# A change to a kernel

A Trainium2 kernel in raw Bass. Each change is traced through the code before it is run; then its result is given, and at the end why.

## The inputs

From the reference program:

~~~python
D_MODEL = 1024
BATCH = 1
SEQ = 256
DEPTH = 2
GRID_W = 64
CTX_LEN = 256
NORM_EPS = 1e-6
N_MOD = 6
HEAD_DIM = 64
N_Q_HEADS = 8
N_KV_HEADS = 2
GROUP = N_Q_HEADS // N_KV_HEADS
ATTN_W = N_Q_HEADS * HEAD_DIM
KV_W = N_KV_HEADS * HEAD_DIM
Q_BLOCK = 128
ROPE_THETA = 10000.0
HYENA_W = D_MODEL // 4
HYENA_SHORT = 3
HYENA_BANDS = 16
HYENA_EMB = 1 + 2 * HYENA_BANDS
HYENA_FFN = 64
HYENA_FAST_DECAY = 0.3
HYENA_SLOW_DECAY = 1.5
HYENA_TARGET = 1e-2
CONF_W = D_MODEL // 4
CONF_K = 31
N_BRANCH = 3
K_OFF = ATTN_W
HY_OFF = K_OFF + 2 * KV_W
CF_OFF = HY_OFF + 3 * HYENA_W
G_OFF = CF_OFF + 2 * CONF_W
IN_W = G_OFF + N_BRANCH * D_MODEL
N_EXPERTS = 16
N_GROUPS = 4
TOPK_GROUPS = 1
TOP_K = 2
EXPERT_FF = D_MODEL // 2
kernel_name = "hybrid_gated_attn_hyena_conformer_moe"
F32 = jnp.float32
~~~

The reference program's inputs, by name, type and shape:

~~~text
x: float32 [1, 256, 1024]
c: float32 [1, 1024]
ctx: float32 [1, 256, 1024]
c_ctx: float32 [1024]
w_mod: float32 [2, 1024, 6144]
b_mod: float32 [2, 6144]
g_norm1: float32 [2, 1024]
g_norm2: float32 [2, 1024]
w_in: float32 [2, 1024, 5120]
q_norm: float32 [2, 64]
k_norm: float32 [2, 64]
hy_short_w: float32 [2, 3, 768]
hy_short_b: float32 [2, 768]
hy_w1: float32 [2, 33, 64]
hy_b1: float32 [2, 64]
hy_w2: float32 [2, 64, 64]
hy_b2: float32 [2, 64]
hy_w3: float32 [2, 64, 512]
hy_freq: float32 [2, 64]
hy_bias: float32 [2, 256]
cf_dw_w: float32 [2, 31, 256]
cf_dw_b: float32 [2, 256]
cf_ln_g: float32 [2, 256]
cf_ln_b: float32 [2, 256]
p_attn: float32 [2, 512, 1024]
p_hyena: float32 [2, 256, 1024]
p_conv: float32 [2, 256, 1024]
w_out: float32 [2, 1024, 1024]
w_router: float32 [1024, 16]
b_router: float32 [16]
w_exp_gate: float32 [2, 16, 1024, 512]
w_exp_up: float32 [2, 16, 1024, 512]
w_exp_down: float32 [2, 16, 512, 1024]
~~~

## The kernel

This version passes the check below. Parts that the changes do not touch are left out, as marked.

~~~python
import math
from contextlib import ExitStack
import numpy as np
import concourse.bass as bass
from concourse import mybir
def shape_constants(seq, hyena_w):
    f = np.float32
    half, quarter = 32, 16
    t = np.arange(seq)
    inv = 10000.0 ** (-np.arange(0, half, 2) / half)
    row, col = (t // 64)[:, None] * inv, (t % 64)[:, None] * inv
    ang = np.concatenate([row, row, col, col], axis=-1).T
# ... lines 13 to 42 left out
def hybrid_backbone(nc, A, out):
    f32, f32r, i32 = mybir.dt.float32, mybir.dt.float32r, mybir.dt.int32
    ALU, ACT, AX = mybir.AluOpType, mybir.ActivationFunctionType, mybir.AxisListType
    MUL, ADD, SUB = ALU.mult, ALU.add, ALU.subtract
    P = 128
    SEQ, D = A["x"].shape[1], A["x"].shape[2]
    DEPTH, NE, FF = A["w_mod"].shape[0], A["w_exp_gate"].shape[1], A["w_exp_gate"].shape[3]
    KT = D // P
    TOK = 2 * SEQ
# ... lines 52 to 58 left out
    PI = 3.1415925
    LAYER_SEMS = (
# ... lines 61 to 72 stand in the diff
        "zr", "vec_in", "fil_in", "fil2_in", "spill",
    )
    units = [("mod", j) for j in range(16)]
    for j in range(8):
        units += [("in", j), ("mod", 16 + j)]
    FIRST_GATE = len(units)
    units += [("gate", 4 + j) for j in range(4)] + [("proj_h", 0)]
    units += [("gate", j) for j in range(4)] + [("proj_a", 0), ("proj_a", 1)]
    units += [("gate", 8 + j) for j in range(4)] + [("proj_c", 0)]
    units += [("out", j) for j in range(4)]
    NU = len(units)
    at = {u: n for n, u in enumerate(units)}
    n_tiles = {"mod": 1, "in": 2, "gate": 2, "proj_h": 8, "proj_a": 4, "proj_c": 8, "out": 2}
    first_tile, total = [], 0
    for kind, _ in units:
        first_tile.append(total)
        total += n_tiles[kind]
    def unit_source(l, n):
        kind, j = units[n]
        if kind == "mod":
            return A["w_mod"][l, :, j * UW:(j + 1) * UW].rearrange("(k p) n -> p k n", p=P)
        if kind in ("in", "gate"):
# ... lines 95 to 98 left out
        if kind == "proj_c":
            return A["p_conv"][l].rearrange("(k p) n -> p k n", p=P)
        if kind == "proj_a":
            return A["p_attn"][l, :, j * 512:(j + 1) * 512].rearrange("(k p) n -> p k n", p=P)
        return A["w_out"][l, :, j * UW:(j + 1) * UW].rearrange("(k p) n -> p k n", p=P)
    def unit_view(buf, n):
        k = {"proj_h": 2, "proj_c": 2, "proj_a": 4}.get(units[n][0], KT)
        return buf[:, :].rearrange("p (k n) -> p k n", k=k)
# ... lines 107 to 113 stand in the diff
        base = [-(-nc.sbuf_base // 64) * 64]
        LIMIT = nc.sbuf_usable_end
        def at_byte(name, shape, dt, off):
            size = 4 * int(np.prod(shape[1:]))
            assert off + size <= LIMIT, (name, off + size - LIMIT)
            return nc.alloc_sbuf_tensor_at(name, shape, dt, offset=off)
# ... lines 120 to 132 left out
        headmean, before = keep("headmean", [P, P]), keep("before", [P, P])
# ... lines 134 to 142 left out
        rsq = keep("rsq", [P, 4, NH])
# ... lines 144 to 148 left out
        R1, R2, R3, R4 = region(16), region(16), region(16), region(16)
        R5, R6, R7, R8 = region(8), region(8), region(8), region(8)
        R9, RK, RV = region(12), region(4), region(2)
        K = 1024
        xT = at_byte("xT", [P, KT, TOK], f32, R7)
        h_hi, h_lo = at_byte("h_hi", [P, KT, TOK], f32r, R1), at_byte("h_lo", [P, KT, TOK], f32r, R2)
# ... lines 155 to 163 left out
        rs = at_byte("rs", [P, TOK], f32, R5 + 6 * K)
        hn = at_byte("hn", [P, 2, TOK], f32, R6)
        hm = at_byte("hm", [P, 2, TOK], f32, R6 + 4 * K)
        feat = at_byte("feat", [33, SEQ], f32, CONV)
        fw1, fw2 = at_byte("fw1", [33, 64], f32, CONV + K), at_byte("fw2", [64, 64], f32, CONV + K + 256)
        fh = at_byte("fh", [64, 2, SEQ], f32, CONV + 2 * K)
# ... lines 170 to 176 stand in the diff
        hs = at_byte("hs", [P, 2, SEQ], f32, R4 + 10 * K)
        hd = at_byte("hd", [P, 2, SEQ], f32, R4 + 12 * K)
        H = at_byte("H", [P, 2, 2, SEQ], f32, R9)
        zraw = at_byte("zraw", [P, 4, TOK], f32, R3)
        zsq = at_byte("zsq", [P, 4, TOK], f32, R3 + 8 * K)
# ... lines 182 to 185 left out
        krs = at_byte("krs", [P, TOK], f32, R6 + 6 * K)
# ... lines 187 to 196 left out
        oh_hi, oh_lo = at_byte("oh_hi", [P, 2, TOK], f32r, R7), at_byte("oh_lo", [P, 2, TOK], f32r, R7 + 4 * K)
        gsig = at_byte("gsig", [P, 2, TOK], f32, R3 + 12 * K)
        probs = at_byte("probs", [P, 3, 512], f32, R9)
        pT = at_byte("pT", [P, 3, 512], f32, R9 + 6 * K)
        oa_hi, oa_lo = at_byte("oa_hi", [P, 4, TOK], f32r, R5), at_byte("oa_lo", [P, 4, TOK], f32r, R6)
        csq = at_byte("csq", [P, 2, TOK], f32, R9)
        crs = at_byte("crs", [P, TOK], f32, R9 + 4 * K)
# ... lines 204 to 207 left out
        wr = at_byte("wr", [P, KT, NE], f32, R9)
# ... lines 209 to 221 left out
        pick = at_byte("pick", [P, 4, P], f32r, R4 + 8 * K)
# ... lines 223 to 238 left out
        bank = [ctx.enter_context(nc.psum_tensor(f"bank{i}", [P, 512], f32)) for i in range(8)]
        x_spill = nc.dram_tensor("x_spill", (P, KT * TOK), f32, kind="Internal").ap()
# ... lines 241 to 244 left out
        def sem(l, name):
            if name in LAYER_SEMS:
                return sems[name]
            if (l, name) not in sems:
                sems[l, name] = ctx.enter_context(nc.semaphore(f"{name}_{l}"))
            return sems[l, name]
        class Program:
            def __init__(self, eng, name):
                self.eng, self.steps, self.count = eng, sem("all", name), 0
# ... lines 254 to 267 left out
        def _(sp):
            def load(l, name, dst, src):
                sp.dma_start(dst, src).then_inc(sem(l, name), 16)
            for name, t in (("c_ident", ident), ("c_ones", ones), ("c_headmean", headmean), ("c_before", before),
                            ("c_iota", iota), ("c_rot", rot), ("c_headsum", headsum), ("c_fold", fold),
                            ("c_first", first), ("c_cos", cosT), ("c_sin", sinT)):
                load("all", "const_in", t[:, :], A[name])
            for l in range(DEPTH):
                def unit(n):
                    if n >= RING:
                        sp.wait_ge(sem(l, "hi"), n - RING + 1)
                        sp.wait_ge(sem(l, "lo"), n - RING + 1)
                    sp.dma_start(unit_view(stage[n % RING], n), unit_source(l, n)).then_inc(sem(l, f"w{n % RING}"), 16)
                T = span(l)
# ... lines 282 to 288 stand in the diff
                        if l == 0:
                            sp.wait_ge(sem("all", "xt_act"), 4)
                            sp.wait_ge(sem("all", "xt_dve"), 4)
                        load(l, "fil2_in", decay[:, :, :], A["c_decay"])
                        load(l, "fil2_in", fwd0[:, :, :, :], A["c_fwd"])
                        load(l, "spill", x_spill, xT[:, :, :].rearrange("p k n -> p (k n)"))
                    if l == 0 and n == at["in", 1]:
                        sp.wait_ge(sem("all", "zeros"), 1)
                        for b in range(NE + 1, NI + 1):
                            load("all", "y_zeroed", y_rows[b * P:(b + 1) * P, :], zero_rows[:, :])
                    if n == at["in", 3]:
                        sp.wait_ge(sem(l, "spill"), 16)
                        sp.wait_ge(sem(l, "h_lo"), KT)
                        load(l, "tab_in", fwd[:, :, :, :], A["c_fwd"])
                        load(l, "tab_in", inv[:, :, :, :], A["c_inv"])
                sp.wait_ge(sem(l, "lo"), NU)
# ... lines 305 to 311 stand in the diff
                    sp.dma_start(estage(j).rearrange("p (k n) -> p k n", k=nr // P), src).then_inc(S(f"ew{j}"), 16)
                def y_out(i):
                    sp.wait_ge(S("e_yev"), i + 1)
                    sp.dma_start(y_rows[bass.ds(i * P, P), :], yrow[:, :]).then_inc(S("y_out"), 16)
# ... lines 316 to 323 left out
                sp.wait_ge(S("rows"), 2 * (T // P))
                sp.wait_ge(S("items_ok"), 1)
# ... lines 326 to 334 left out
                sp.sem_inc(sem("all", "engine_done"), 1)
                sp.wait_ge(sem("all", "layer_done"), l + 1)
            sp.wait_ge(sem("all", "rows_out"), 2 * 16)
        @block.gpsimd
        def _(pool):
            def load(l, name, dst, src):
                pool.dma_start(dst, src).then_inc(sem(l, name), 16)
            for l in range(DEPTH):
                T = span(l)
# ... lines 344 to 357 stand in the diff
                    if t == 0:
# ... lines 359 to 366 left out
                pool.sem_inc(sem("all", "engine_done"), 1)
        @block.scalar
        def _(act):
            a = Program(act, "act_steps")
            def fn(out_, in_, f, **kw):
                return nc.scalar.activation(out_, in_, f, **kw)
            def load(l, name, dst, src):
                act.dma_start(dst, src).then_inc(sem(l, name), 16)
            for l in range(DEPTH):
# ... lines 376 to 379 left out
                def split(n):
                    act.wait_ge(S(f"w{n % RING}"), 16 * (n // RING + 1))
                    if n >= RING:
                        act.wait_ge(S("zr"), first_tile[n - RING + 1])
                    fn(whi[n % RING][:, :], stage[n % RING][:, :], ACT.Copy).then_inc(S("hi"), 1)
                def tile_ready(m):
                    act.wait_ge(S("zr"), m + 1)
                def z(m):
# ... lines 388 to 394 stand in the diff
                act.wait_ge(sem(l, "vec_zero"), 1)
                rows = [(0, A["b_mod"][l].rearrange("(r p) -> r p", p=P)), (48, A["g_norm1"][l].rearrange("(r p) -> r p", p=P)),
                        (56, A["g_norm2"][l].rearrange("(r p) -> r p", p=P)),
                        (64, A["hy_short_w"][l].rearrange("k (c p) -> (k c) p", p=P)),
                        (82, A["hy_short_b"][l].rearrange("(r p) -> r p", p=P)), (88, A["cf_dw_b"][l].rearrange("(r p) -> r p", p=P)),
                        (90, A["cf_ln_g"][l].rearrange("(r p) -> r p", p=P)), (92, A["cf_ln_b"][l].rearrange("(r p) -> r p", p=P))]
                for r0, src in rows:
                    load(l, "vec_in", vrow1[r0:r0 + src.shape[0], :], src)
# ... lines 403 to 417 left out
                if l == 0:
                    act.wait_ge(sem("all", "c_in"), 32)
                    fn(crow_s[:, :], crow[:, :], ACT.Silu).then_inc(sem("all", "c_silu"), 1)
                    act.wait_ge(sem("all", "cT"), 1)
                    act.wait_ge(sem("all", "cst_zero"), 1)
                    fn(cst[:, :, 0:2], bank[1][:, 0:16].rearrange("p (s k) -> p k s", s=2), ACT.Copy).then_inc(sem("all", "c_hi"), 1)
                    for k in range(0, KT, 2):
                        act.wait_ge(sem("all", "xt"), k + 1)
                        fn(xT[:, k, :], bank[k][:, :], ACT.Copy).then_inc(sem("all", "xt_act"), 1)
                def squares(k0, k1):
                    for k in range(k0, k1):
# ... lines 429 to 432 left out
                        fn(sq[:, k % 2, 0:T], xT[:, k, 0:T], ACT.Square).then_inc(S("n2_sq"), 1)
                split(0)
                split(1)
                for n, (kind, j) in enumerate(units):
# ... lines 437 to 449 left out
                    if n in (0, 1):
                        for k in range(4 * n, 4 * n + 4):
                            if l == 0:
                                act.wait_ge(sem("all", "xt_dve" if k % 2 else "xt_act"), k // 2 + 1)
                            fn(sq1[:, k, :], xT[:, k, :], ACT.Square).then_inc(S("n1_sq"), 1)
# ... lines 455 to 458 left out
                    if 0 <= n - H_SLOT < KT:
                        k = n - H_SLOT
                        act.wait_ge(S("hn"), k + 1)
                        if k >= 2:
                            act.wait_ge(S("h_lo"), k - 1)
                        for s in range(2):
                            c = slice(s * SEQ, (s + 1) * SEQ)
                            fn(hm[:, k % 2, c], hn[:, k % 2, c], ACT.Identity, scale=amp[:, 0, k, s:s + 1],
                               bias=modT[:, 2 * k + s:2 * k + s + 1]).then_inc(S("hm"), 1)
                        act.wait_ge(S("hm"), 2 * (k + 1))
                        fn(h_hi[:, k, :], hm[:, k % 2, :], ACT.Copy).then_inc(S("h_hi"), 1)
                    if kind == "in" and j < 2:
                        for t in range(2):
# ... lines 472 to 475 left out
                            fn(zsq[:, i, 0:T], zraw[:, i, 0:T], ACT.Square).then_inc(S("q_sq"), 1)
# ... lines 477 to 490 stand in the diff
                        act.wait_ge(S(f"zf{m % 2}"), m // 2 + 1)
# ... lines 492 to 500 stand in the diff
                        for t in range(2):
# ... lines 502 to 504 left out
                                act.wait_ge(S("short"), i - 3)
# ... lines 506 to 511 stand in the diff
                    if kind == "in" and j >= 6:
# ... lines 513 to 520 left out
                    if n == at["mod", 23]:
                        for t in range(2):
                            act.wait_ge(S("hy_o"), t + 1)
                            fn(oh_hi[:, t, 0:T], hyo[:, t, 0:T], ACT.Copy).then_inc(S("oh_hi"), 1)
                    i = n - HEAD0
                    if 1 <= i <= NH:
                        act.wait_ge(S("pT"), NF * (i - 1) + 1)
                        if i >= 2:
                            act.wait_ge(S("pv"), i - 1)
                        fn(pT[:, 0, :], bank[5][:, :], ACT.Copy).then_inc(S("pT_act"), 1)
                    if kind == "gate":
                        for t in range(2):
                            tile_ready(m + t)
                            g = 2 * (j % 4) + t
                            if n < at["gate", 0] and j == 4 and t == 0:
                                act.wait_ge(S("glu_ok"), 2)
                                act.wait_ge(S("oh_lo"), 2)
# ... lines 538 to 542 left out
                    if 1 <= i <= NH and NS == 2:
                        act.wait_ge(S("pT"), NF * i)
                        fn(pT[:, 2, :], bank[5][:, :], ACT.Copy).then_inc(S("pT_act"), 1)
                    if 0 <= i < NH:
                        act.wait_ge(S("nmax"), i + 1)
                        if i >= 1:
                            act.wait_ge(S("pT"), NF * i)
                        for c in range(T // P):
                            src = bank[2 + c][:, :] if c < 2 else bank[4][:, (c - 2) * 256:(c - 1) * 256]
                            dst = probs[:, c, :] if c < 2 else probs[:, 2, (c - 2) * 256:(c - 1) * 256]
                            ins = fn(dst, src, ACT.Exp, bias=small[:, 4 + c:5 + c], scale=rsq[:, c, i:i + 1],
                                     accum_out=small[:, 8 + c:9 + c])
                            ins.then_inc(S("exp"), 1)
                    if 1 <= i <= NH:
                        if i % 2 == 0:
                            act.wait_ge(S("pv"), i)
                            fn(oa_hi[:, i // 2 - 1, 0:T], bank[7][:, 0:T], ACT.Copy).then_inc(S("oa_hi"), 1)
                    if n == at["gate", 8]:
# ... lines 561 to 566 stand in the diff
                            fn(co[:, t, 0:T], conv[:, t, 0:T], ACT.Silu, scale=vec[:, 90 + t:91 + t],
                               bias=vec[:, 92 + t:93 + t]).then_inc(S("cf_o"), 1)
                            act.wait_ge(S("cf_o"), t + 1)
                            fn(oc_hi[:, t, 0:T], co[:, t, 0:T], ACT.Copy).then_inc(S("oc_hi"), 1)
                    if kind == "proj_c":
# ... lines 572 to 575 left out
                act.wait_ge(S("mean_sq"), 5)
                fn(rs[:, 0:T], rs[:, 0:T], ACT.Sqrt).then_inc(S("root"), 1)
                for k in range(KT):
                    act.wait_ge(S("hn"), KT + k + 1)
# ... lines 580 to 591 left out
                act.wait_ge(S("hi"), NU)
                act.wait_ge(S("zr"), total)
                act.sem_inc(S("e_hi"), EW)
                act.sem_inc(S("y_out"), 16)
                def esplit(i, j):
                    act.wait_ge(S(f"ew{j}"), (i + 1) * 16)
                    act.wait_ge(S("e_used"), i * EW + j + 1)
                    fn(half_unit(whi, j % EP), estage(j), ACT.Copy).then_inc(S("e_hi"), 1)
                def gathered(i):
                    act.wait_ge(S("e_used"), i * EW - 4 + EP)
# ... lines 602 to 635 left out
                act.sem_inc(sem("all", "engine_done"), 1)
                if l == DEPTH - 1:
                    for t in range(2):
                        act.wait_ge(sem("all", "orow_ok"), 2 * (t + 1))
                        act.dma_start(out[0, t * P:(t + 1) * P, :], orow[:, t, :]).then_inc(sem("all", "rows_out"), 16)
                    act.wait_ge(sem("all", "rows_out"), 32)
        @block.vector
        def _(dve):
            v = Program(dve, "dve_steps")
            V = nc.vector
            def tt(o, x, y, op):
                return V.tensor_tensor(o, x, y, op)
# ... lines 648 to 651 left out
            V.memset(cst[:, :, :].bitcast(f32), 0.0).then_inc(sem("all", "cst_zero"), 1)
            V.memset(zero_rows[:, :], 0.0).then_inc(sem("all", "zeros"), 1)
            v.then(V.memset(glu[:, :, :, :], 0.0))
            dve.wait_ge(sem("all", "const_in"), 11 * 16)
            for l in range(DEPTH):
# ... lines 657 to 661 left out
                def split(n):
                    dve.wait_ge(S("hi"), n + 1)
                    if n >= RING:
                        dve.wait_ge(S("zr"), first_tile[n - RING + 1])
                    tt(wlo[n % RING][:, :], stage[n % RING][:, :], whi[n % RING][:, :].bitcast(f32), SUB).then_inc(S("lo"), 1)
                def tile_ready(m):
                    dve.wait_ge(S("zr"), m + 1)
# ... lines 669 to 672 left out
                def modulation(half):
                    lo_, hi_ = (0, 32) if half == 0 else (32, 96)
                    dve.wait_ge(S("modcol"), 8 if half == 0 else 24)
                    b = vec[:, lo_ // 2:hi_ // 2].unsqueeze(2).to_broadcast([P, (hi_ - lo_) // 2, 2])
                    v.then(tt(modT[:, lo_:hi_].rearrange("p (c s) -> p c s", s=2), bank[7][:, lo_:hi_].rearrange("p (c s) -> p c s", s=2), b, ADD))
                    sc = (16, 64)[half]
                    g = vec[:, 48 + 8 * half:56 + 8 * half].unsqueeze(2).to_broadcast([P, KT, 2])
                    src = modT[:, sc:sc + 16].rearrange("p (k s) -> p k s", s=2)
                    v.then(ts(amp[:, half, :, :], src, 1.0, None, ADD))
                    v.then(tt(amp[:, half, :, :], amp[:, half, :, :], g, MUL))
# ... lines 683 to 685 left out
                def inverse_rms(name, T_, bnk):
                    dve.wait_ge(S(f"{name}_stat"), KT)
                    ts(rs[:, 0:T_], bnk[:, 0:T_], 1.0 / D, EPS, MUL, ADD).then_inc(S("mean_sq"), 1)
                    dve.wait_ge(S("root"), 1 if name == "n1" else 5)
# ... lines 690 to 696 stand in the diff
                def vectors():
                    dve.wait_ge(S("vecT"), 1)
# ... lines 699 to 701 left out
                if l == 0:
                    dve.wait_ge(sem("all", "c_hi"), 1)
                    tt(cst[:, :, 2:4], bank[1][:, 0:16].rearrange("p (s k) -> p k s", s=2), cst[:, :, 0:2].bitcast(f32), SUB).then_inc(sem("all", "c_lo"), 1)
                    for k in range(1, KT, 2):
                        dve.wait_ge(sem("all", "xt"), k + 1)
                        V.tensor_copy(xT[:, k, :], bank[k][:, :]).then_inc(sem("all", "xt_dve"), 1)
# ... lines 708 to 729 left out
                split(0)
                split(1)
# ... lines 732 to 738 stand in the diff
                    if n in (1, 3):
                        sine_argument(n // 2)
                    if n == 5:
                        dve.wait_ge(S("fil2_in"), 32)
# ... lines 743 to 749 stand in the diff
                            v.then(tt(hfil[:, t, :], hfil[:, t, :], hinv[:, :], MUL))
                        v.then(V.memset(hfil[0:1, 0, SEQ:2 * SEQ], 0.0))
                        v.step(tt(hs[:, :, :], hfil[:, :, 0:SEQ], hfil[:, :, SEQ:2 * SEQ], ADD))
# ... lines 753 to 774 stand in the diff
                            dve.wait_ge(S(f"zf{(m + t) % 2}"), (m + t) // 2 + 1)
                            if i == 0:
                                dve.wait_ge(S("h_lo"), KT)
                            ts(q[:, i, 0:T], zraw[:, i, 0:T], vcol(94), None, MUL).then_inc(S("q_g"), 1)
                    if n == Q_SLOT:
                        dve.wait_ge(S("q_stat"), 1)
# ... lines 781 to 786 stand in the diff
                            dve.wait_ge(S("q_rot"), 4)
                            dve.wait_ge(S("q_g"), i + 1)
                            v.then(tt(ropet[:, i % 2, :], bank[2 + i // 2][:, (i % 2) * SEQ:(i % 2 + 1) * SEQ], sinT[:, :], MUL))
                            v.then(tt(q[:, i, 0:SEQ], q[:, i, 0:SEQ], cosT[:, :], MUL))
                            tt(q[:, i, 0:SEQ], q[:, i, 0:SEQ], ropet[:, i % 2, :], ADD).then_inc(S("q_ok"), 1)
# ... lines 792 to 802 stand in the diff
                        v.then(tt(kraw[:, 0:SEQ], kraw[:, 0:SEQ], ropet[:, 0, :], ADD))
                        if l == 0:
                            dve.wait_ge(sem("all", "y_zeroed"), (NI - NE) * 16)
# ... lines 806 to 846 left out
                    if n == at["mod", 23]:
                        for t in range(2):
                            dve.wait_ge(S("y_hy"), t + 1)
                            tt(hyo[:, t, 0:T], bank[5 + t][:, 0:T], zhy[:, t, 0:T], MUL).then_inc(S("hy_o"), 1)
                            dve.wait_ge(S("oh_hi"), t + 1)
                            tt(oh_lo[:, t, 0:T], hyo[:, t, 0:T], oh_hi[:, t, 0:T].bitcast(f32), SUB).then_inc(S("oh_lo"), 1)
                        modulation(1)
                        dve.sem_inc(S("mod_done"), 1)
                    if kind in ("proj_h", "proj_a", "proj_c"):
                        mg = first_tile[at["gate", {"proj_h": 7, "proj_a": 3, "proj_c": 11}[kind]]]
                        for t in range(2):
                            dve.wait_ge(S(f"zf{(mg + t) % 2}"), (mg + t) // 2 + 1)
                        for t in range(n_tiles[kind]):
# ... lines 860 to 863 left out
                            if kind == "proj_h":
                                tt(merged[:, g, 0:T], gates[:, g, 0:T], zt, MUL).then_inc(free, 1)
                                dve.wait_ge(free, (m + t) // 2 + 1)
                                dve.sem_inc(S("mg_h"), 1)
                            else:
# ... lines 869 to 874 stand in the diff
                        if i >= 2:
                            dve.wait_ge(S("pv"), i - 1)
                        V.tensor_copy(pT[:, 1, :], bank[6][:, :]).then_inc(S("pT_dve"), 1)
                    if 0 <= i < NH:
# ... lines 879 to 884 left out
                        stt(small[:, 4:4 + NT], small[:, 0:NT], -1.0, rsq[:, 0:NT, i], MUL, MUL).then_inc(S("nmax"), 1)
                        dve.wait_ge(S("exp"), NT * (i + 1))
                        v.then(V.reciprocal(small[:, 12:12 + NT], small[:, 8:8 + NT]))
                        for c in range(NT):
                            p_ = probs[:, c, :] if c < 2 else probs[:, 2, (c - 2) * 256:(c - 1) * 256]
                            ts(p_, p_, small[:, 12 + c:13 + c], None, MUL).then_inc(S("probs"), 1)
# ... lines 891 to 897 stand in the diff
                        if taps_done == 31:
                            dve.sem_inc(S("conv_ok"), 1)
                    if n == at["gate", 8]:
# ... lines 901 to 903 left out
                    if n == at["gate", 9]:
                        dve.wait_ge(S("cf_var"), 1)
                        ts(crs[:, 0:T], bank[6][:, 0:T], 1.0 / 256, EPS, MUL, ADD).then_inc(S("mean_sq"), 1)
                        dve.wait_ge(S("root"), 4)
                        v.then(V.reciprocal(crs[:, 0:T], crs[:, 0:T]))
                        for t in range(2):
                            tt(conv[:, t, 0:T], conv[:, t, 0:T], crs[:, 0:T], MUL).then_inc(S("cf_n"), 1)
                    if n == at["gate", 10]:
                        for t in range(2):
# ... lines 913 to 919 stand in the diff
                            for s in range(NS):
                                c = slice(s * SEQ, (s + 1) * SEQ)
                                ins = stt(xT[:, k, c], z(m + t)[:, c], shift(2, k, s), xT[:, k, c], MUL, ADD)
# ... lines 923 to 926 left out
                for k in range(KT):
                    if k >= 2:
                        dve.wait_ge(S("h2"), NS * (k - 1))
                    tt(hn[:, k % 2, 0:T], xT[:, k, 0:T], rs[:, 0:T], MUL).then_inc(S("hn"), 1)
                W = NT * NE
                dve.wait_ge(sem("all", "b_in"), 16)
# ... lines 933 to 983 left out
                dve.wait_ge(S("places"), 1)
# ... lines 985 to 999 left out
                ts(items_i[0:1, NI:NI + 1], end[0:1, NE - 1:NE], -1.0, None, ADD).then_inc(S("items_ok"), 1)
# ... lines 1001 to 1015 left out
                dve.wait_ge(S("lo"), NU)
                dve.wait_ge(S("zr"), total)
                dve.sem_inc(S("e_lo"), EW)
                def esplit(i, j):
                    dve.wait_ge(S("e_hi"), i * EW + j + 1 + EW)
                    dve.wait_ge(S("e_used"), i * EW + j + 1)
                    tt(half_unit(wlo, j % EP), estage(j), half_unit(whi, j % EP).bitcast(f32), SUB).then_inc(S("e_lo"), 1)
                def picks(i, col):
# ... lines 1024 to 1031 stand in the diff
                    dve.wait_ge(S("e_used"), i * EW - 4 + EP)
                    V.tensor_copy(xg_lo[:, 4 * c:4 * c + 4, :].rearrange("p k n -> p (k n)"), bank[4 + c][:, :]).then_inc(S("xg_lo"), 1)
                def item(i, more):
# ... lines 1035 to 1039 left out
                    dve.wait_ge(S("e_used"), i * EW + 8 + EP)
# ... lines 1041 to 1044 left out
                    tt(a_lo[:, :, :].rearrange("p k n -> p (k n)"), bank[0][:, :], a_hi[:, :, :].rearrange("p k n -> p (k n)").bitcast(f32), SUB).then_inc(S("a_lo"), 1)
# ... lines 1046 to 1053 left out
                dve.wait_ge(S("items_ok"), 1)
# ... lines 1055 to 1063 left out
                dve.sem_inc(S("rows_ok"), 1)
                for t in range(NT):
# ... lines 1066 to 1073 left out
                    for k in range(KT):
# ... lines 1075 to 1077 left out
                        stt(xT[:, k, c_], bank[b][:, (k % 4) * P:(k % 4 + 1) * P], shift(5, k, s), xT[:, k, c_], MUL, ADD).then_inc(S("x_moe"), 1)
                dve.wait_ge(S("x_moe"), NT * KT)
                dve.sem_inc(S("moe_x"), 1)
                if l < DEPTH - 1:
                    dve.wait_ge(sem("all", "engine_done"), 4 * (l + 1))
                    dve.sem_clear(range(numbers[0], numbers[-1] + 1)).then_inc(sem("all", "layer_done"), 1)
                else:
                    for t in range(2):
                        for c in range(2):
                            dve.wait_ge(sem("all", "oT"), 2 * t + c + 1)
                            V.tensor_copy(orow[:, t, c * 512:(c + 1) * 512], bank[2 * t + c][:, :]).then_inc(sem("all", "orow_ok"), 1)
                    dve.sem_inc(sem("all", "layer_done"), 1)
        @block.tensor
        def _(pe):
# ... lines 1092 to 1094 left out
            pe.wait_ge(sem("all", "const_in"), 11 * 16)
            for l in range(DEPTH):
                T = span(l)
                NS = seqs(l)
                NF = 3 if NS == 2 else 2
                NT = T // P
# ... lines 1101 to 1107 stand in the diff
                    T_(bank[6][:, NVEC1:NVEC1 + NVEC2], vrow2[0:NVEC2, :], NVEC2).then_inc(S("vecT"), 1)
                if l == 0:
                    vectors()
                    pe.wait_ge(sem("all", "c_silu"), 1)
                    T_(bank[1][:, 0:16], crow_s[:, :], 16).then_inc(sem("all", "cT"), 1)
                    pe.wait_ge(sem("all", "x_in"), 32)
# ... lines 1114 to 1117 left out
                            pe.wait_ge(sem("all", "c_lo"), 1)
                        for t in range(4):
                            ins = T_(bank[k][:, t * P:(t + 1) * P], xrow[:, t, k * P:(k + 1) * P])
                        ins.then_inc(sem("all", "xt"), 1)
                    pe.wait_ge(sem("all", "xt_act"), 4)
                    pe.wait_ge(sem("all", "xt_dve"), 4)
# ... lines 1124 to 1132 left out
                def mod_columns(jj):
                    mm = first_tile[at["mod", jj]]
                    pe.wait_ge(S(f"zf{mm % 2}"), mm // 2 + 1)
                    if jj == 8:
                        pe.wait_ge(S("mod_done"), 1)
# ... lines 1138 to 1146 left out
                for n, (kind, j) in enumerate(units):
# ... lines 1148 to 1153 left out
                            pe.wait_ge(sem("all", "c_lo"), 1)
# ... lines 1155 to 1158 left out
                    if kind in ("in", "gate", "out"):
# ... lines 1160 to 1164 left out
                        for t in range(2):
# ... lines 1166 to 1173 left out
                            ins.then_inc(S("zr"), 1)
                    if kind in ("proj_h", "proj_a", "proj_c"):
# ... lines 1176 to 1178 left out
                        for t in range(n_tiles[kind]):
# ... lines 1180 to 1183 left out
                            ins.then_inc(S("zr"), 1)
# ... lines 1185 to 1210 left out
                    if n == 6:
                        pe.wait_ge(S("f_abs"), 2)
# ... lines 1213 to 1219 stand in the diff
                            for t in range(2):
                                MM(o, fwd0[:, 0, t, f * P:(f + 1) * P], hs[:, t, :], start=(t == 0), stop=False)
                            MM(o, ones[0:1, :], hrow_d[:, :], start=False, stop=True)
# ... lines 1223 to 1227 left out
                    if n == Q_SLOT:
                        pe.wait_ge(S("q_sq"), 4)
                        for i in range(4):
                            for t in range(NT):
                                c = t * NH + 2 * i
                                ins = MM(bank[6][:, c:c + 2], zsq[:, i, t * P:(t + 1) * P], headsum[:, :], start=True, stop=True)
                        ins.then_inc(S("q_stat"), 1)
                        for i in range(4):
                            pe.wait_ge(S("q_g"), i + 1)
                            MM(bank[2 + i // 2][:, (i % 2) * SEQ:(i % 2 + 1) * SEQ], rot[:, :], q[:, i, 0:SEQ], start=True, stop=True).then_inc(S("q_rot"), 1)
                    if n == K_SLOT:
                        pe.wait_ge(S("k_sq"), 1)
                        pe.wait_ge(S("H_ok"), 1)
                        MM(bank[4][:, :], headmean[:, :], ksq[:, :], start=True, stop=True).then_inc(S("k_stat"), 1)
                        mv = first_tile[at["in", 2]] + 1
# ... lines 1243 to 1249 left out
                    if n == U_SLOT:
                        pe.wait_ge(S("v_ok"), 1)
                        pe.wait_ge(S("q_ok"), 4)
# ... lines 1253 to 1305 left out
                    if 1 <= i <= NH:
                        if NS == 2:
                            pe.wait_ge(S("pT_act"), NS * (i - 1) + 1)
# ... lines 1309 to 1311 left out
                            ins.then_inc(S("pT"), 1)
                        h = i - 1
                        if h % 2 == 0:
                            if h == 0:
                                pe.wait_ge(S("mod_done"), 2)
# ... lines 1317 to 1320 left out
                        pe.wait_ge(S("pT_act"), NS * (i - 1) + 1)
                        pe.wait_ge(S("pT_dve"), i)
                        for kt in range(4):
                            ins = MM(o[:, 0:SEQ], vv(kt), pT[:, kt // 2, (kt % 2) * 256:(kt % 2 + 1) * 256], start=(kt == 0), stop=(kt == 3))
                        if NS == 2:
                            pe.wait_ge(S("pT_act"), NS * i)
                            for kt in range(2):
                                ins = MM(o[:, SEQ:TOK], vv(2 + kt), pT[:, 2, kt * 256:(kt + 1) * 256], start=(kt == 0), stop=(kt == 1))
                        ins.then_inc(S("pv"), 1)
                    if n == at["gate", 8]:
# ... lines 1331 to 1334 left out
                    if n == at["gate", 9]:
                        pe.wait_ge(S("cf_sq"), 2)
                        for t in range(2):
# ... lines 1338 to 1344 stand in the diff
                        ins = MM(bank[0][:, t * NE:(t + 1) * NE], h2T[:, k, t * P:(t + 1) * P], wr[:, k, :], start=(k == 0), stop=(k == KT - 1))
# ... lines 1346 to 1352 left out
                pe.wait_ge(S("routed"), 1)
# ... lines 1354 to 1361 left out
                ins.then_inc(S("places"), 1)
                pe.wait_ge(S("row_lo"), 2 * NT)
                pe.sem_inc(S("e_used"), EP)
                pe.sem_inc(S("g_lo"), 2)
                pe.wait_ge(S("items_ok"), 1)
                last = pe.value_load(items_i[0:1, NI:NI + 1], min_val=NE - 1, max_val=NI - 1)
                def gather(i, q0, q1):
                    for q_ in range(q0, q1):
# ... lines 1370 to 1372 left out
                        if q_ == 0:
                            pe.wait_ge(S("pick"), i + 1)
# ... lines 1375 to 1427 left out
                pe.sem_inc(sem("all", "engine_done"), 1)
# ... lines 1429 to 1434 left out
                            ins.then_inc(sem("all", "oT"), 1)
# ... lines 1436 to 1457 left out
~~~

## The check

Each version is built for the chip and then run in the instruction-level simulator with its race detector on. The run must end, and the outputs must be finite and agree with the reference within bounds. A version can fail by a data race, a semaphore race, a deadlock, NaN or inf, wrong values, a read of memory that it has not written, or a refusal by the build. The simulator fills memory that was never written with NaN and refuses most reads of bytes that still belong to an earlier tile.

## Change 1, to the kernel above

~~~diff
--- before.py
+++ after.py
@@ -61,12 +61,12 @@
         "hn", "mean_sq", "root",
         "H_ok", "U", "Y", "aT", "a_hi", "a_lo", "act_a", "affin", "cf_mean", "cf_n", "cf_o",
         "cf_sq", "cf_var", "cf_xc", "comb0", "combT", "combined", "conv_ok", "e_hi", "e_lo",
-        "e_used", "e_yev", "down_free", "ew0", "ew1", "ew2", "ew3", "ew4", "ew5", "ew6", "ew7", "ew8", "ew9", "ew10", "ew11",
+        "e_used", "e_yev", "ew0", "ew1", "ew2", "ew3", "ew4", "ew5", "ew6", "ew7", "ew8", "ew9", "ew10", "ew11",
         "exp", "f_abs", "f_arg", "f_mm", "f_raw", "f_sd", "f_sin",
         "g_hi", "g_lo", "glu_free", "glu_ok", "h2", "h_hi", "h_lo", "hi",
         "hm", "hy_o", "k_g", "k_ok", "k_rot", "k_sq", "k_stat", "lo", "logits", "m_hi",
         "m_lo", "mg_a", "mg_c", "mg_h", "mod_done", "modcol", "moe_x", "n1_sq", "n1_stat", "n2_sq", "n2_stat", "nmax", "oa_hi", "oa_lo", "oc_hi", "oc_lo",
-        "oh_hi", "oh_lo", "pT", "pT_act", "pT_dve", "pick", "pick_t", "places", "probs", "pv", "q_g", "q_ok", "q_rot", "q_sq", "q_stat", "items_ok", "routed",
+        "oh_hi", "oh_lo", "pT", "pT_act", "pT_dve", "pick", "places", "probs", "pv", "q_g", "q_ok", "q_rot", "q_sq", "q_stat", "items_ok", "routed",
         "row_hi", "row_lo", "rows", "rows_ok", "score", "short", "silu", "tab_in", "u", "uT",
         "u_act", "u_dve", "v_ok", "vecT", "vec_ok", "vec_zero", "vrows", "w0", "w1", "w2",
         "x_moe", "xg_hi", "xg_lo", "y_hy", "y_out", "zf0", "zf1",
@@ -107,7 +107,7 @@
     HEAD0 = FIRST_GATE - 1
     NH = 8
     H_SLOT = at["mod", 8]
-    Q_SLOT, K_SLOT, KROT_SLOT = at["mod", 17], at["mod", 18], at["in", 3]
+    Q_SLOT, K_SLOT, KROT_SLOT = at["mod", 17], at["mod", 18], at["mod", 19]
     U_SLOT, Y_SLOT = at["mod", 21], at["in", 7]
     ctx = ExitStack()
     with ctx:
@@ -170,7 +170,7 @@
         fw3 = at_byte("fw3", [64, 512], f32, RV)
         hfil = at_byte("hfil", [P, 2, 512], f32, R9 + 4 * K)
         habs = at_byte("habs", [P, 2, 512], f32, R9 + 8 * K)
-        hrow_d = at_byte("hrow_d", [1, SEQ], f32, R3)
+        hrow_d = at_byte("hrow_d", [1, SEQ], f32, R9 + 3 * K)
         decay = at_byte("decay", [P, 2, 512], f32, R4)
         fwd0 = at_byte("fwd0", [P, 2, 2, SEQ], f32, R4 + 4 * K)
         hinv = at_byte("hinv", [P, 512], f32, R4 + 8 * K)
@@ -282,7 +282,7 @@
                 S = lambda name, l=l: sem(l, name)
                 if l > 0:
                     sp.wait_ge(sem("all", "layer_done"), l)
-                    sp.sem_inc(sem("all", "layer_begun"), 1)
+                    sp.sem_inc(sem("all", "passed"), 1)
                 for n in range(NU):
                     unit(n)
                     if n == RING - 1:
@@ -305,7 +305,7 @@
                 def expert_unit(e, i, j):
                     sp.wait_ge(S("e_lo"), i * EW + j + 1)
                     if j == 8:
-                        sp.sem_inc(S("down_free"), 1)
+                        sp.sem_inc(sem("all", "passed"), 1)
                     w, r0, nr = ((A["w_exp_gate"], j % 4, 2 * P) if j < 4 else (A["w_exp_up"], j % 4, 2 * P) if j < 8
                                  else (A["w_exp_down"], j % 4, P))
                     src = w[l, bass.ds(e, 1), r0 * nr:(r0 + 1) * nr, :].rearrange("a (k p) n -> p (a k) n", p=P)
@@ -344,14 +344,17 @@
                 S = lambda name, l=l: sem(l, name)
                 if l > 0:
                     pool.wait_ge(sem("all", "layer_done"), l)
-                    pool.sem_inc(sem("all", "layer_begun"), 1)
+                    pool.sem_inc(sem("all", "passed"), 1)
+                HALF = KT * TOK // 2
+                pool.wait_ge(S("zr"), first_tile[at["gate", 0]])
+                pool.wait_ge(S("spill"), 16)
+                load(l, "x_back", xT[:, 0:KT // 2, :], x_spill[:, 0:HALF])
                 for t in range(KT):
                     pool.wait_ge(S("m_hi"), t + 1)
                     nc.gpsimd.tensor_tensor(m_lo[:, t, 0:T], merged[:, t, 0:T], m_hi[:, t, 0:T].bitcast(f32), SUB).then_inc(S("m_lo"), 1)
                 pool.wait_ge(S("zr"), first_tile[at["out", 0]])
-                pool.wait_ge(S("spill"), 16)
-                load(l, "x_back", xT[:, :, :], x_spill)
-                load(l, "x_back", wr[:, :, :], A["w_router"].rearrange("(k p) n -> p k n", p=P))
+                load(l, "x_back2", xT[:, KT // 2:, :], x_spill[:, HALF:])
+                load(l, "x_back2", wr[:, :, :], A["w_router"].rearrange("(k p) n -> p k n", p=P))
                 if l == 0:
                     pool.wait_ge(sem("all", "y_zeroed"), (NI - NE) * 16)
                 for t in range(T // P):
@@ -388,7 +391,7 @@
                     return bank[m % 2]
                 if l > 0:
                     act.wait_ge(sem("all", "layer_done"), l)
-                    act.sem_inc(sem("all", "layer_begun"), 1)
+                    act.sem_inc(sem("all", "passed"), 1)
                 if l == 0:
                     load("all", "x_in", xrow[:, 0:2, :], A["x"][0].rearrange("(t p) n -> p t n", p=P))
                     load("all", "x_in", xrow[:, 2:4, :], A["ctx"][0].rearrange("(t p) n -> p t n", p=P))
@@ -477,14 +480,6 @@
                     if n == 4:
                         act.wait_ge(S("mean_sq"), 1)
                         fn(rs[:, :], rs[:, :], ACT.Sqrt).then_inc(S("root"), 1)
-                    if n == Q_SLOT:
-                        act.wait_ge(S("mean_sq"), 2)
-                        NQ = (T // P) * NH
-                        fl = rsq[:, :, :].rearrange("p t h -> p (t h)")
-                        fn(fl[:, 0:NQ], fl[:, 0:NQ], ACT.Sqrt).then_inc(S("root"), 1)
-                    if n == at["gate", 9]:
-                        act.wait_ge(S("mean_sq"), 4)
-                        fn(crs[:, 0:T], crs[:, 0:T], ACT.Sqrt).then_inc(S("root"), 1)
                     if kind == "in" and j == 2:
                         tile_ready(m)
                         fn(kraw[:, :], z(m)[:, :], ACT.Copy).then_inc(S(f"zf{m % 2}"), 1)
@@ -492,9 +487,12 @@
                         fn(ksq[:, :], kraw[:, :], ACT.Square).then_inc(S("k_sq"), 1)
                         tile_ready(m + 1)
                         fn(vT[:, :], z(m + 1)[:, :], ACT.Copy).then_inc(S(f"zf{(m + 1) % 2}"), 1)
+                    if n == Q_SLOT + 1:
+                        act.wait_ge(S("mean_sq"), 2)
+                        NQ = (T // P) * NH
+                        fl = rsq[:, :, :].rearrange("p t h -> p (t h)")
+                        fn(fl[:, 0:NQ], fl[:, 0:NQ], ACT.Sqrt).then_inc(S("root"), 1)
                     if n == K_SLOT:
-                        act.wait_ge(S("mean_sq"), 3)
-                        fn(krs[:, :], krs[:, :], ACT.Sqrt).then_inc(S("root"), 1)
                         act.wait_ge(S("vrows"), 1)
                         fn(vr[:, :, :].rearrange("p t n -> p (t n)"), bank[5][:, :], ACT.Copy).then_inc(S("v_ok"), 1)
                     if kind == "in" and 3 <= j < 6:
@@ -506,6 +504,9 @@
                             if i < 4:
                                 act.wait_ge(S("q_ok"), 4)
                             fn(zraw[:, i % 4, 0:T], z(m + t)[:, 0:T], ACT.Copy).then_inc(S(f"zf{(m + t) % 2}"), 1)
+                    if n == K_SLOT + 1:
+                        act.wait_ge(S("mean_sq"), 3)
+                        fn(krs[:, :], krs[:, :], ACT.Sqrt).then_inc(S("root"), 1)
                     if n == U_SLOT:
                         act.wait_ge(S("uT"), 1)
                         fn(urow[:, 0, 0:T], bank[5][:, 0:T], ACT.Copy).then_inc(S("u_act"), 1)
@@ -561,6 +562,9 @@
                         for t in range(2):
                             act.wait_ge(S("cf_xc"), t + 1)
                             fn(csq[:, t, 0:T], conv[:, t, 0:T], ACT.Square).then_inc(S("cf_sq"), 1)
+                    if n == at["gate", 9]:
+                        act.wait_ge(S("mean_sq"), 4)
+                        fn(crs[:, 0:T], crs[:, 0:T], ACT.Sqrt).then_inc(S("root"), 1)
                     if n == at["gate", 10]:
                         for t in range(2):
                             act.wait_ge(S("cf_n"), t + 1)
@@ -690,7 +694,7 @@
                     v.then(V.reciprocal(rs[:, 0:T_], rs[:, 0:T_]))
                 if l > 0:
                     dve.wait_ge(sem("all", "layer_done"), l)
-                    dve.sem_inc(sem("all", "layer_begun"), 1)
+                    dve.sem_inc(sem("all", "passed"), 1)
                 dve.sem_inc(S("glu_free"), 1)
                 v.then(V.memset(vrow1[:, :], 0.0))
                 V.memset(vrow2[:, :], 0.0).then_inc(S("vec_zero"), 1)
@@ -732,7 +736,15 @@
                 taps_done = 0
                 for n, (kind, j) in enumerate(units):
                     m = first_tile[n]
-                    if n + 2 < NU:
+                    if n == H_SLOT:
+                        modulation(0)
+                        dve.sem_inc(S("mod_done"), 1)
+                    if 0 <= n - H_SLOT < KT:
+                        k = n - H_SLOT
+                        if k >= 2:
+                            dve.wait_ge(S("hm"), 2 * (k - 1))
+                        tt(hn[:, k % 2, :], xT[:, k, :], rs[:, :], MUL).then_inc(S("hn"), 1)
+                    if n + 2 < NU and kind not in ("proj_h", "proj_a", "proj_c"):
                         split(n + 2)
                     if n == 0 and l > 0:
                         vectors()
@@ -743,7 +755,7 @@
                         for t in range(2):
                             dve.wait_ge(S("f_mm"), 3 + t)
                             tt(hfil[:, t, :], bank[4 + t][:, :], decay[:, t, :], MUL).then_inc(S("f_raw"), 1)
-                    if n == 7:
+                    if n == at["in", 0]:
                         dve.wait_ge(S("f_mm"), 5)
                         v.then(V.reciprocal(hinv[:, :], bank[6][:, :]))
                         for t in range(2):
@@ -753,22 +765,14 @@
                         tt(hd[:, :, :], hfil[:, :, 0:SEQ], hfil[:, :, SEQ:2 * SEQ], SUB).then_inc(S("f_sd"), 1)
                     if n == 4:
                         inverse_rms("n1", TOK, bank[2])
-                    if n == 8:
+                    if n == at["mod", 17]:
                         dve.wait_ge(S("f_mm"), 6)
                         v.step(V.tensor_copy(H[:, 0, :, :].rearrange("p f n -> p (f n)"), bank[3][:, :]))
                         V.tensor_copy(H[:, 1, :, :].rearrange("p f n -> p (f n)"), bank[4][:, :]).then_inc(S("H_ok"), 1)
-                    if n == H_SLOT:
-                        modulation(0)
-                        dve.sem_inc(S("mod_done"), 1)
-                    if 0 <= n - H_SLOT <= KT:
+                    if 1 <= n - H_SLOT <= KT:
                         k = n - H_SLOT
-                        if k < KT:
-                            if k >= 2:
-                                dve.wait_ge(S("hm"), 2 * (k - 1))
-                            tt(hn[:, k % 2, :], xT[:, k, :], rs[:, :], MUL).then_inc(S("hn"), 1)
-                        if k >= 1:
-                            dve.wait_ge(S("h_hi"), k)
-                            tt(h_lo[:, k - 1, :], hm[:, (k - 1) % 2, :], h_hi[:, k - 1, :].bitcast(f32), SUB).then_inc(S("h_lo"), 1)
+                        dve.wait_ge(S("h_hi"), k)
+                        tt(h_lo[:, k - 1, :], hm[:, (k - 1) % 2, :], h_hi[:, k - 1, :].bitcast(f32), SUB).then_inc(S("h_lo"), 1)
                     if kind == "in" and j < 2:
                         for t in range(2):
                             i = 2 * j + t
@@ -781,6 +785,7 @@
                         NQ = NT * NH
                         fl = rsq[:, :, :].rearrange("p t h -> p (t h)")
                         ts(fl[:, 0:NQ], bank[6][:, 0:NQ], 1.0, 64.0 * EPS, MUL, ADD).then_inc(S("mean_sq"), 1)
+                    if n == Q_SLOT + 1:
                         dve.wait_ge(S("root"), 2)
                         v.then(V.reciprocal(fl[:, 0:NQ], fl[:, 0:NQ]))
                         for i in range(4):
@@ -792,11 +797,12 @@
                     if n == K_SLOT:
                         dve.wait_ge(S("k_stat"), 1)
                         ts(krs[:, :], bank[4][:, :], EPS, None, ADD).then_inc(S("mean_sq"), 1)
+                    if n == K_SLOT + 1:
                         dve.wait_ge(S("root"), 3)
                         v.then(V.reciprocal(krs[:, :], krs[:, :]))
                         v.then(tt(kraw[:, :], kraw[:, :], krs[:, :], MUL))
                         ts(kraw[:, :], kraw[:, :], vcol(95), None, MUL).then_inc(S("k_g"), 1)
-                    if n == KROT_SLOT:
+                    if n == KROT_SLOT + 1:
                         dve.wait_ge(S("k_rot"), 1)
                         v.then(tt(ropet[:, 0, :], bank[4][:, 0:SEQ], sinT[:, :], MUL))
                         v.then(tt(kraw[:, 0:SEQ], kraw[:, 0:SEQ], cosT[:, :], MUL))
@@ -869,6 +875,8 @@
                                 tt(gates[:, g, 0:T], gates[:, g, 0:T], zt, MUL).then_inc(free, 1)
                                 dve.wait_ge(free, (m + t) // 2 + 1)
                                 tt(merged[:, g, 0:T], merged[:, g, 0:T], gates[:, g, 0:T], ADD).then_inc(S("mg_a" if kind == "proj_a" else "mg_c"), 1)
+                    if kind in ("proj_h", "proj_a", "proj_c"):
+                        split(n + 2)
                     i = n - HEAD0
                     if 1 <= i <= NH:
                         dve.wait_ge(S("pT"), NF * (i - 1) + 2)
@@ -891,7 +899,7 @@
                     if 1 <= i <= NH and i % 2 == 0:
                         dve.wait_ge(S("oa_hi"), i // 2)
                         tt(oa_lo[:, i // 2 - 1, 0:T], bank[7][:, 0:T], oa_hi[:, i // 2 - 1, 0:T].bitcast(f32), SUB).then_inc(S("oa_lo"), 1)
-                    if at["in", 7] <= n < at["gate", 8] and taps_done < 31:
+                    if at["in", 7] <= n < at["gate", 8] and n + 1 != at["proj_h", 0] and taps_done < 31:
                         more = 2 if n < FIRST_GATE else 4
                         taps(taps_done, taps_done + more)
                         taps_done = min(31, taps_done + more)
@@ -913,7 +921,7 @@
                             dve.wait_ge(S("oc_hi"), t + 1)
                             tt(oc_lo[:, t, 0:T], co[:, t, 0:T], oc_hi[:, t, 0:T].bitcast(f32), SUB).then_inc(S("oc_lo"), 1)
                     if kind == "out":
-                        dve.wait_ge(S("x_back"), 32)
+                        dve.wait_ge(S("x_back" if j < 2 else "x_back2"), 16 if j < 2 else 32)
                         for t in range(2):
                             k = 2 * j + t
                             tile_ready(m + t)
@@ -1024,8 +1032,6 @@
                     dve.wait_ge(S("g_lo"), i * 2 + 2)
                     for t in range(NT):
                         ins = ts(pick[:, t, :], iota[:, :], posm[:, t, col], None, ALU.is_equal)
-                        if t < NT - 1:
-                            ins.then_inc(S("pick_t"), 1)
                     ins.then_inc(S("pick"), 1)
                 def gathered(i, c):
                     dve.wait_ge(S("g_lo"), i * 2 + c + 3)
@@ -1101,7 +1107,7 @@
                 S = lambda name, l=l: sem(l, name)
                 if l > 0:
                     pe.wait_ge(sem("all", "layer_done"), l)
-                    pe.sem_inc(sem("all", "layer_begun"), 1)
+                    pe.sem_inc(sem("all", "passed"), 1)
                 def vectors():
                     pe.wait_ge(S("vec_in"), 16 * 16)
                     T_(bank[6][:, 0:NVEC1], vrow1[0:NVEC1, :], NVEC1)
@@ -1213,7 +1219,7 @@
                         for t in range(2):
                             ins = MM(bank[6][:, :], ones[:, :], habs[:, t, :], start=(t == 0), stop=(t == 1))
                         ins.then_inc(S("f_mm"), 1)
-                    if n == 7:
+                    if n == at["in", 1]:
                         pe.wait_ge(S("f_sd"), 1)
                         for f in range(2):
                             o = bank[3][:, f * SEQ:(f + 1) * SEQ]
@@ -1338,7 +1344,7 @@
                             ins = MM(bank[6][:, 0:T], ones[:, :], csq[:, t, 0:T], start=(t == 0), stop=(t == 1))
                         ins.then_inc(S("cf_var"), 1)
                 square_sums(KT - 2, KT)
-                pe.wait_ge(S("x_back"), 32)
+                pe.wait_ge(S("x_back2"), 32)
                 pe.wait_ge(S("h2"), NS * KT)
                 for t in range(NT):
                     for k in range(KT):
~~~

### Trace

1. The hunks in order.
- LAYER_SEMS loses `down_free` and `pick_t`.
- KROT_SLOT moves from `at["in", 3]` to `at["mod", 19]`.
- `hrow_d` moves from R3 to R9 + 3 K.
- SP, Pool, ACT, DVE and PE increment `passed` instead of `layer_begun` and `down_free`.
- Pool loads x back in two halves, on `x_back` and `x_back2`.
- ACT moves three Sqrt blocks (`rsq`, `krs`, `crs`) later.
- DVE moves `modulation(0)` and `hn` ahead of the split, and delays the split on proj units.
- DVE filter normalisation goes from n == 7 to `at["in", 0]`, and the H copy out of banks 3 and 4 goes from n == 8 to `at["mod", 17]`.
- DVE's q, k and k-rotation work shifts one unit later.
- DVE skips taps just before `proj_h`, changes the `out` wait, and drops `pick_t`.
- PE's H matmuls into bank 3 and its partner go from n == 7 to `at["in", 1]`. The router waits on `x_back2`.

2. Unit numbers. mod 0..15 are n = 0..15. Then in0 = 16, mod16 = 17, in1 = 18, mod17 = 19, in2 = 20, mod18 = 21, in3 = 22, mod19 = 23, mod21 = 27, in7 = 30, mod23 = 31. gate4..7 are 32..35, proj_h 36, gate0..3 37..40, proj_a 41 and 42, gate8..11 43..46, proj_c 47, out 48..51, and NU = 52. H_SLOT = 8, Q_SLOT = 19, K_SLOT = 21, and KROT_SLOT goes from 22 to 23.

3. Semaphore names. `passed` has no printed wait, so its increments meet none. `x_back2` is outside LAYER_SEMS, and `sem()` allocates it per layer. Two loads of 16 give 32, and both later readers wait for 32. `x_back` receives 16 and its reader waits for 16. This closes.

4. Does `hrow_d` at R9 + 3 K lose its bytes? H is [P,2,2,256] fp32, 4096 bytes at R9, so `hrow_d` shares partition 0 of H's last kilobyte. PE reads it at n = 18 in `MM(o, ones[0:1, :], hrow_d[:, :], ...)`. DVE writes H at n = 19 after `dve.wait_ge(S("f_mm"), 6)`. The Trainium skill's tensor-engine page says matmuls complete in program order, so the sixth `f_mm` covers that read if it sits on the last filter matmul; its line is left out. `hfil` starts at R9 + 4 K, just past it. The old place at R3 would have met `zraw`, written at n = 16. The load of `hrow_d` is left out. Nothing printed fails here.

5. Does the early x_back damage R7? KT*TOK*4 = 16384 bytes, so the first half is 8192 bytes, exactly R7. `oh_hi` and `oh_lo` fill R7 and are read by proj_h, n = 36. Pool waits `first_tile[at["gate", 0]]`, which counts every tile of n = 36 as finished. The spill wait still stands before it. The second half waits for `first_tile[at["out", 0]]`. On the printed lines this closes.

6. Do the delayed Sqrt blocks form a cycle? `mean_sq` 2 is produced by DVE at n = 19; ACT meets it at n = 20 after copying in2's tiles, and DVE waits `root` 2 at n = 20. PE needs `lo` 21 for in2, and split(20) ran at DVE n = 18. No cycle. For k: `k_stat` comes at PE n = 21, DVE adds EPS at n = 21, ACT roots at n = 22 after `q_ok` 4 (given at DVE n = 20), and DVE gives `k_g` at n = 22. PE rotates at n = 23 and DVE reads at n = 24. No cycle is found.

7. Does delaying split on proj units starve PE? At n = 36, split(38) comes after the merge, while PE n = 36 and 37 use `lo` 37 and 38, from DVE n = 34 and 35. At 41 and 42, split(42) came at n = 40. Taps: n = 30 and 31 give 4, then n = 32..42 without 35 leave room for up to 10 trips of up to 4, so 31 is reached. Closed.

8. Who else uses banks 3 and 4 between the new filter matmuls and the H copy? PE at n = 18 waits `f_sd` 1 (DVE at n = 16) and writes `bank[3][:, f * SEQ:(f + 1) * SEQ]`. DVE then copies at n = 19: `v.step(V.tensor_copy(H[:, 0, ...], bank[3][:, :]))` and next bank 4, with `H_ok` after the second copy.
PE at Q_SLOT, also n = 19, runs `MM(bank[2 + i // 2][...], rot[:, :], q[:, i, 0:SEQ], ...)`. For i = 0 and 1 this is bank 2. For i = 2 and 3 it is bank 3, columns 0..255 and 256..511. Question: what makes PE hold i = 2 until DVE has read bank 3?

9. PE's printed waits there are `q_sq` 4 and `q_g` i + 1. `q_sq` comes from ACT, squaring `zraw` at n = 16 and 18. `q_g` 3 and 4 come from DVE at n = 18 (in, j = 1), before DVE enters n = 19. The H copy follows in DVE program order, after split(21) as well. So `q_g` 4 says nothing about the copy. In the old order the copy stood at n = 8, ahead of every `q_g`, and `q_g` carried it; that cover is gone.

10. Could another PE wait between n = 18 and the rotation carry it? PE's n = 19 weights need split(19), done at DVE n = 17. Its z bank is freed by ACT's `zf` from in1's `zraw` copies; those wait on tiles, not on H. `H_ok` is waited for by PE only at K_SLOT, n = 21, guarding bank 4. The q_stat matmuls into bank 6 add only `q_sq`. Some of PE's lines near 1138-1158 and 1185-1210 are left out and are not guessed at; the printed lines hold no H_ok wait before n = 21.

11. Run by hand: PE finishes f_mm 6, does unit 19, four small groups in bank 6, then i = 0, 1, 2. DVE meanwhile does split(21), a whole stage-wide subtract that can wait on `hi` 22, before it begins the bank 3 copy. With `q_g` already at 4, PE may overwrite bank 3 before or during the copy. The Trainium skill's PSUM page says TensorE writing and VectorE reading one bank and quadrant together raises a collision, and asks for a semaphore guard by bank.

12. `pick_t` removal: PE waits only `pick`, attached to the last `is_equal` write of the NT. This is a lesser question behind an earlier fault.

13. Ranking: the bank 3 pair is met first, in layer 0 at n = 19, and is unordered whatever the timing, so a race detector should report it before any wrong H values reach an output. The forecast is a data race between the q rotation's matmul and the H copy.

Verdict before the run: it fails with a data race (chance of passing: 7 in 100).

### Result

The version failed with a data race.

~~~text
PsumBankConflict: PSUM bank conflict (core 0): PE WRITE(bank3) and the earlier DVE READ(bank3) both use PSUM bank 3, partitions 0-31, and nothing orders them: the earlier instruction is DVE instruction #79 and engine PE is only synchronized with DVE instructions through #76.
Prior Instruction I-2835 : DVE TensorCopy wait:S[f_mm]>=6 out=[dt.float32@H_109_set:[[1024, 128], [1, 512]]] in=[dt.float32@bank3_set:[[512, 128], [1, 512]]]  update:S[dve_steps_all]++1
Current Instruction I-5786 :  PE Matmult wait:S[q_g]>=3 out=[dt.float32@bank3_set:[[512, 128], [1, 256]]] in=[dt.float32@q_112_set+1024:[[2048, 128], [1, 256]], dt.float32@rot_63_set:[[128, 128], [1, 128]]] start_tensor_calc=True stop_tensor_calc=True tile_size=(128, 128) tile_position=(0, 0)  update:S[q_rot]++1
Prior Instruction Traceback:
  File
~~~

## Trying a fix

Steps 8 to 11 found this. DVE #79, the TensorCopy of bank3 into H, is the unordered read; `q_g` >= 3 covers DVE only through #76. PE needs `H_ok` before rotating into bank 3, after `q_stat`, which DVE may await later.

~~~diff
--- before.py
+++ after.py
@@ -1239,4 +1239,5 @@
                                 ins = MM(bank[6][:, c:c + 2], zsq[:, i, t * P:(t + 1) * P], headsum[:, :], start=True, stop=True)
                         ins.then_inc(S("q_stat"), 1)
+                        pe.wait_ge(S("H_ok"), 1)
                         for i in range(4):
                             pe.wait_ge(S("q_g"), i + 1)
~~~

`H_ok` follows both H copies, so every rotation matmul now comes after the bank 3 read. No cycle appears: DVE needs `f_mm` 6, given by PE at n = 18, and its split(21) needs only earlier tiles; `q_stat` is already issued. The count stays 1 per layer, and the K_SLOT wait still holds. The remaining risk is a second fault among moved blocks or left-out R4 and R9 neighbours. Chance of passing: 82 in 100.

The patched version passed the check.

The run confirms that `H_ok` orders the rotation after the bank 3 copy and that the wait makes no cycle; the patched version was not run on a chip. The patch cures the fault and keeps the change. It also holds i = 0 and 1, which write bank 2; a wait at i = 2 would leave them their overlap with the copies. The forecast's "its split(21) needs only earlier tiles" is false: that split also waits for `hi` 22 from ACT. That `f_mm` 6 comes from PE at n = 18 rests on a left-out line.

## Why change 1 failed

The deciding rule is in the Trainium skill's PSUM page: guard by bank and quadrant, since TensorE writing and VectorE reading the same one together is an error and gives wrong data. Before the change, the copy stood ahead of every `q_g` in DVE order, so `q_g` ordered it. On a chip the values could be wrong as well (not run).

The trace in hindsight. The forecast before the first run was right. Steps 8 and 9 decided it. Step 1 has one false phrase: "q, k and k-rotation work shifts one unit later". The q and k work that follows the waits for `root` moves by one (the `mean_sq` writes stay at n = 19 and 21), but the DVE k-rotation goes from n = 22 to `KROT_SLOT + 1` = 24, two units; step 6 uses 24 correctly. Step 11 counts "four small groups in bank 6", but the loop issues 4 * NT matmuls, each its own group with `start=True, stop=True`; the verdict does not depend on it. Step 10 rests partly on left-out PE lines, and the message confirms that none of them supplied the order. Steps 4 and 5 lean on unprinted loads and uses. The patched version passed with the new `hrow_d` place, the split `x_back` and the removed `pick_t`, which settles those doubts for the simulator only.

To carry over. When a copy out of a PSUM bank is moved later on its engine, find the next writer of that bank and check that an increment for which it, or an earlier instruction on its engine, waits is still ordered after the copy.
